# A change to a kernel

A Trainium2 kernel in Tile for eight cores. Each change is traced through the code before it is run; then its result is given, and at the end why.

## The inputs

From the reference program:

~~~python
D_MODEL = 1024
BATCH = 1
SEQ = 512
DEPTH = 2
GRID_W = 64
CTX_LEN = 256
N_MIXERS = 2
NORM_EPS = 1e-6
ATTN_HEADS = 16
ATTN_KV_HEADS = 4
HEAD_DIM = D_MODEL // ATTN_HEADS
ATTN_GROUP = ATTN_HEADS // ATTN_KV_HEADS
Q_WIDTH = ATTN_HEADS * HEAD_DIM
KV_WIDTH = ATTN_KV_HEADS * HEAD_DIM
QKV_WIDTH = Q_WIDTH + 2 * KV_WIDTH
AXIS_DIM = HEAD_DIM // 2
ROPE_THETA = 10000.0
Q_BLOCK = 128
HGRN_WIDTH = D_MODEL
HGRN_EXPAND = 128
HGRN_HEADS = HGRN_WIDTH // HGRN_EXPAND
HGRN_DK = HGRN_EXPAND
HGRN_DV = HGRN_WIDTH // HGRN_HEADS
HGRN_CHUNK = 64
FFN_HIDDEN = ((8 * D_MODEL // 3 + 255) // 256) * 256
N_ATTN_LAYERS = (DEPTH + 1) // 2
N_HGRN_LAYERS = DEPTH // 2
kernel_name = 'hybrid_gqa_hgrn2_adaln_prefix_dit'
_drawn_inputs = setup_float32
def setup_float32(seed: int = 0) -> dict:
    key = jax.random.key(0)
    ks = jax.random.split(key, 19)
    D = D_MODEL
    def nrm(k, shape, scale):
        return jax.random.normal(k, shape, jnp.float32) * scale
    return {
        'x': nrm(ks[0], (BATCH, SEQ, D), 1.0),
        'c': nrm(ks[1], (BATCH, D), 1.0),
        'ctx': nrm(ks[2], (BATCH, CTX_LEN, D), 1.0),
        'c_ctx': nrm(ks[3], (D,), 1.0),
        'ada_w': nrm(ks[4], (DEPTH, D, 6 * D), 0.5 * D ** -0.5),
        'ada_b': nrm(ks[5], (DEPTH, 6 * D), 0.02),
        'norm_mix_w': 1.0 + nrm(ks[6], (DEPTH, D), 0.05),
        'norm_ffn_w': 1.0 + nrm(ks[7], (DEPTH, D), 0.05),
        'attn_w_qkv': nrm(ks[8], (N_ATTN_LAYERS, D, QKV_WIDTH), D ** -0.5),
        'attn_q_norm': 1.0 + nrm(ks[9], (N_ATTN_LAYERS, HEAD_DIM), 0.05),
        'attn_k_norm': 1.0 + nrm(ks[10], (N_ATTN_LAYERS, HEAD_DIM), 0.05),
        'attn_w_o': nrm(ks[11], (N_ATTN_LAYERS, Q_WIDTH, D), Q_WIDTH ** -0.5),
        'hgrn_w_in': nrm(ks[12], (N_HGRN_LAYERS, D, 5 * HGRN_WIDTH), D ** -0.5),
        'hgrn_lb_logits': nrm(ks[13], (DEPTH, HGRN_WIDTH), 0.5),
        'hgrn_out_norm': 1.0 + nrm(ks[14], (N_HGRN_LAYERS, HGRN_WIDTH), 0.05),
        'hgrn_w_o': nrm(ks[15], (N_HGRN_LAYERS, HGRN_WIDTH, D), HGRN_WIDTH ** -0.5),
        'ffn_w_in': nrm(ks[16], (DEPTH, D, 2 * FFN_HIDDEN), D ** -0.5),
        'ffn_w_out': nrm(ks[17], (DEPTH, FFN_HIDDEN, D), FFN_HIDDEN ** -0.5),
        'final_norm_w': 1.0 + nrm(ks[18], (D,), 0.05),
    }
def setup_float32(seed=0):
    import zlib
    import numpy as np
    out = dict(_drawn_inputs(seed))
    spreads = {}
    factors = {'ctx': 3.822,
     'norm_mix_w': 3.68,
     'attn_q_norm': 8.0,
     'attn_k_norm': 8.0,
     'hgrn_out_norm': 7.002,
     'norm_ffn_w': 3.188}
    for name, (base, spread) in spreads.items():
        noise = np.random.default_rng([zlib.crc32(name.encode()), seed]).standard_normal(out[name].shape)
        drawn = base * np.exp(spread * noise) if base else spread * noise
        out[name] = __import__('jax').numpy.asarray(drawn.astype(out[name].dtype))
    for name, factor in factors.items():
        out[name] = (out[name] * factor).astype(out[name].dtype)
    return out
def setup_inputs():
    return {k: jnp.asarray(v).astype(jnp.bfloat16) for k, v in setup_float32(0).items()}
~~~

## The kernel

This version passes the check below. Parts that the changes do not touch are left out, as marked.

~~~python
import ml_dtypes
import numpy as np
import concourse.bass as bass
from concourse import mybir
BF = mybir.dt.bfloat16
F32 = mybir.dt.float32
FR = mybir.dt.float32r
U16 = mybir.dt.uint16
AF = mybir.ActivationFunctionType
OP = mybir.AluOpType
AX = mybir.AxisListType
G8 = [list(range(8))]
# ... lines 13 to 35 left out
def kernel(tc, ins, outs):
    nc = tc.nc
    V, A, P, T, S = nc.vector, nc.scalar, nc.gpsimd, nc.tensor, nc.sync
    out = outs[0]
    D = 1024
# ... lines 41 to 48 left out
    import contextlib
    es = contextlib.ExitStack()
    with es:
        W = es.enter_context(tc.sbuf_pool(name="w", bufs=1))
        K = es.enter_context(tc.sbuf_pool(name="k", bufs=1))
        X = es.enter_context(tc.sbuf_pool(name="x", bufs=2))
        PS = es.enter_context(tc.psum_pool(name="ps", bufs=4))
        PB = es.enter_context(tc.psum_pool(name="pb", bufs=2))
        def wt(shape, dt=BF, name=None, tag=None):
            return W.tile(shape, dt, name=name, tag=tag or name)
        def psb(name="mm"):
            return PS.tile([128, 512], F32, tag="mm", name=name)
        mod_all = [wt([128, 8, 12], F32, f"mod_all{l}") for l in range(2)]
        o0_all = [wt([128, 8, 256], BF, f"o0_all{p}") for p in range(3)]
        h1_all = [wt([128, 8, 260], BF, f"h1_all{p}") for p in range(3)]
# ... lines 64 to 69 stand in the diff
        sem_iter = iter(cc.sems)
        def gather(dst, src):
            sem = next(sem_iter)
            n = cc.remote_dma_broadcast_einops(dst[:], src, remote_sem=sem, repeat="R p f -> S p R f")
            cc.wait_inc(sem, n, acquire=[dst[:]])
        def alltoall(dst, src):
# ... lines 76 to 81 stand in the diff
        A.activation(epsd[:], epsd[:], AF.Exp)
        vrow1 = wt([16, 128], BF, "vrow1")
        A.dma_start(out=vrow1[0:8, :], in_=ins["c"][0, :].rearrange("(c p) -> c p", p=128))
        A.dma_start(out=vrow1[8:16, :], in_=ins["c_ctx"][:].rearrange("(c p) -> c p", p=128))
        identb = wt([128, 128], BF, "identb")
# ... lines 87 to 95 left out
        A.dma_start(out=vrow[32:44, :], in_=ins["ada_b"][:, :].rearrange("l (c p) -> (l c) p", p=128))
        P.dma_start(out=vrow[0:16, :], in_=ins["norm_mix_w"][:, :].rearrange("l (c p) -> (l c) p", p=128))
        P.dma_start(out=vrow[16:32, :], in_=ins["norm_ffn_w"][:, :].rearrange("l (c p) -> (l c) p", p=128))
        A.dma_start(out=vrow[44:52, :], in_=ins["hgrn_out_norm"][0, :].rearrange("(c p) -> c p", p=128))
        P.dma_start(out=vrow[52:60, :], in_=ins["final_norm_w"][:].rearrange("(c p) -> c p", p=128))
        P.dma_start(out=vrow[60:62, :], in_=ins["hgrn_lb_logits"][:, :])
        NV = 62
        xt = []
        mine0 = []
        def load_x(i):
            t = X.tile([128, D], BF, tag="t2k", bufs=7, name=f"x{i}")
# ... lines 107 to 113 left out
        wqkv = X.tile([128, 8, 256], BF, tag="send", name="wqkv")
# ... lines 115 to 122 left out
        A.dma_start(out=const[:], in_=const_d[:, :])
        identf = const[:, 0:128]
        rope = const[:, 128:512].rearrange("p (s i a c) -> p s i a c", s=3, i=4, a=2)
        qkw = wt([128, 2, 64], BF, "qkw")
        P.dma_start(out=qkw[:, 0, :], in_=ins["attn_q_norm"][0:1, :].partition_broadcast(128))
        P.dma_start(out=qkw[:, 1, :], in_=ins["attn_k_norm"][0:1, :].partition_broadcast(128))
        identr = wt([128, 128], FR, "identr")
# ... lines 130 to 132 left out
        def warm(n):
            ps = psb("ps_warm")
            for _ in range(n):
                T.matmul(ps[:], identb[:], wz[:], start=True, stop=True)
        wo0 = wt([128, 8, 128], BF, "wo0")
        hwi = wt([128, 8, 5, 128], BF, "hwi")
        wo1 = wt([128, 8, 128], BF, "wo1")
        fwi = [wt([128, 8, 2, 352], BF, "fwi0")]
        fwo = [wt([128, 3, D], BF, f"fwo{l}") for l in range(2)]
# ... lines 142 to 152 left out
        def load_group1():
            hold(wo0[0:1, 0, 0:1], mod_all[0][0:1, 0, 0:1])
            S.dma_start(out=wo0[:], in_=ins["attn_w_o"][0].rearrange("(c p) n -> p c n", p=128))
            load_ffn(0)
# ... lines 157 to 169 left out
        def rsq(dst, src, n):
            V.tensor_scalar(src, src, 1.0 / n, EPS, OP.mult, OP.add)
            P.tensor_tensor(dst, src, mhalf[:, 0:dst.shape[1]], OP.pow)
        pt = PS.tile([128, 96], BF, tag="mm", name="pt_c")
# ... lines 174 to 185 left out
        pv = PS.tile([128, 96], BF, tag="mm", name="pt_v")
        T.transpose(pv[:, 0:NV], vrow[0:NV, :], identb[0:NV, 0:NV])
# ... lines 188 to 192 left out
        onorm = vec[:, 44:52]
        fnorm = vec[:, 52:60]
        lbl = vec[:, 60:62]
        mods = []
        def mod_stage(l):
            ps = psb("ps_mod")
            for k in range(8):
                for j in range(6):
                    T.matmul(ps[:, 4 * j:4 * j + 4], adaw[l][:, k, j * 128:(j + 1) * 128],
                             sc[:, k].rearrange("p x l -> p (x l)"), start=k == 0 and j == 0, stop=k == 7, skip_group_check=True)
            mine = wt([128, 6, 2], F32, f"mod_mine{l}")
            psv = ps[:, 0:24].rearrange("p (j x l) -> p j x l", x=2, l=2)
            V.tensor_tensor(mine[:], psv[:, :, 0, :], adab[l].unsqueeze(2).to_broadcast([128, 6, 2]), OP.add)
# ... lines 206 to 224 stand in the diff
            g = wt([128, 2], F32, name)
            V.tensor_copy(g[:], src[:, bass.ds(vpid, 1), :].rearrange("p o l -> p (o l)"))
            return g
        def own_gate(l, at, name, f=1.0):
# ... lines 229 to 238 stand in the diff
        def transpose_x(p):
            for h in range(2):
                ps = PS.tile([128, 4, 256], BF, tag="mm", name="ps_xT")
                for c in range(4):
# ... lines 243 to 304 stand in the diff
        def qkv_mm(p):
            ps = psb("ps_qkv")
            n = 1 if p == 0 else 0
            for i in range(2):
                for k in range(8):
# ... lines 310 to 351 stand in the diff
                T.transpose(pq[:, 1, i, :], qk[:, i, 2:4, :].rearrange("p h d -> p (h d)"), identr[:])
            A.copy(qT[:, 256 * p:256 * p + 256], pq[:, 0].rearrange("p i n -> p (i n)").bitcast(F32))
            A.copy(kT[:, 256 * p:256 * p + 256], pq[:, 1].rearrange("p i n -> p (i n)").bitcast(F32))
        def attn_scores(i, h):
            ns = 2 if i < 2 else 6
            sl = slice(64 * h, 64 * h + 64)
            sc_ = PB.tile([128, 1024], F32, tag="sc", name="ps_sc")
            n = ns * 128
            for lo in range(0, n, 512):
                hi = min(n, lo + 512)
                T.matmul(sc_[:, lo:hi], qT[sl, i * 128:(i + 1) * 128], kT[sl, lo:hi], start=True, stop=True)
            st = X.tile([128, 4], F32, tag="ast", bufs=4, name="ast")
            V.tensor_reduce(st[:, 0:1], sc_[:, 0:n], AX.X, OP.max)
            V.tensor_scalar(st[:, 1:2], st[:, 0:1], -0.125, None, OP.mult)
            pr = X.tile([128, 768], BF, tag="t2k", bufs=7, name="prob")
# ... lines 367 to 401 stand in the diff
            V.tensor_copy(pay[:, 256:258], ps[:, 0:2])
            V.tensor_tensor(pay[:, 258:260], ps[:, 0:2], pay[:, 256:258], OP.subtract)
            gather(dst, pay[:])
        def proj_residual(src, wo, h, gate, n):
            ps = psb("ps_y")
            for k in range(8):
                T.matmul(ps[:, 0:n], wo[:, k, :], src(k), start=k == 0, stop=k == 7)
            V.scalar_tensor_tensor(h, ps[:, 0:n], gate, h, OP.mult, OP.add)
        def rstd_tok(hall):
            ss = X.tile([128, 2], F32, tag="rss", name="rss")
            V.tensor_reduce(ss[:], hall[:, :, 256:260].rearrange("p r (x i) -> p i r x", i=2), AX.XY, OP.add)
            rt = X.tile([128, 2], FR, tag="rst", bufs=6, name="rst")
            rsq(rt[:], ss[:], D)
            return rt
        def rstd_bcast(rt):
            ps = psb("ps_rb")
            for i in range(2):
                T.matmul(ps[:, i * 128:(i + 1) * 128], rt[:, i:i + 1].to_broadcast([128, 128]), identr[:], start=True, stop=True)
            rb = X.tile([128, 256], F32, tag="rb", name="rb")
            A.copy(rb[:], ps[:, 0:256])
            return rb
        HT = ((0, 128), (1, 128), (2, 96))
        def ffn_bias(l):
            shb = wt([128, 8, 2], BF, f"shb2_{l}")
            V.tensor_copy(shb[:], mods[l]["sh2"])
            ps = psb("ps_fb")
            for ht, m in HT:
                for au in range(2):
                    o = (ht * 2 + au) * 2
                    for k in range(8):
                        T.matmul(ps[0:m, o:o + 2], fwi[l][:, k, au, ht * 128:ht * 128 + m], shb[:, k, :], start=k == 0, stop=k == 7)
            fb = wt([128, 3, 2, 2], F32, f"fb{l}")
            V.tensor_copy(fb[:, 0:2].rearrange("p t a n -> p (t a n)"), ps[:, 0:8])
            V.tensor_copy(fb[0:96, 2].rearrange("p a n -> p (a n)"), ps[0:96, 8:12])
            fbh = wt([128, 3, 2], F32, f"fbh{l}")
# ... lines 437 to 480 stand in the diff
                T.matmul(ps[:, 0:256], identb[:], r[:, k, :], start=k == 0, stop=k == 7)
            V.scalar_tensor_tensor(h, ps[:, 0:256], gate, h, OP.mult, OP.add)
        def dump(n, ap):
            if DBG:
                DBG(nc, nc.sync, n, ap)
        def hp(p):
# ... lines 487 to 546 stand in the diff
        for j in range(4):
            for k in range(8):
                T.matmul(ps[:, 2 * j:2 * j + 2], hwi[:, k, j, :], shb1[:, k, :], start=k == 0, stop=k == 7)
        hb = wt([128, 4, 2], F32, "hb")
# ... lines 551 to 566 stand in the diff
        A.activation(lb[:, 0:1], lb[:, 0:1], AF.Exp)
        V.tensor_scalar(lb[:, 0:1], lb[:, 0:1], 1.0, None, OP.add)
        V.reciprocal(lb[:, 1:2], lb[:, 0:1])
        V.tensor_scalar(lb[:, 2:3], lb[:, 1:2], -1.0, 1.0, OP.mult, OP.add)
        V.tensor_scalar(lb[:, 2:3], lb[:, 2:3], 0.5, None, OP.mult)
        V.tensor_scalar(lb[:, 3:4], lb[:, 1:2], LB_FLOOR, lb[:, 2:3], OP.max, OP.add)
# ... lines 573 to 578 left out
        qgv = wt([128, 1792], BF, "qgv", tag="qkvh")
        qh, gh = qgv[:, 0:512], qgv[:, 512:1024]
        vh = qgv[:, 1024:1792].rearrange("p (j n) -> p j n", j=6)
        def hin(p):
# ... lines 583 to 593 stand in the diff
            V.tensor_tensor(tz[:], ps[:].rearrange("p (a t) -> p a t", a=2), rb2, OP.mult)
# ... lines 595 to 606 stand in the diff
                    for k in range(8):
                        T.matmul(ps[:, d * 256:(d + 1) * 256], hwi[:, k, d, :], hn[:, k, 0:256], start=k == 0, stop=k == 7)
                tq = X.tile([128, 2, 256], F32, tag="t2k", bufs=7, name="tq")
                V.tensor_tensor(tq[:], ps[:].rearrange("p (a t) -> p a t", a=2), rb2, OP.mult)
# ... lines 611 to 622 stand in the diff
        cx = cls[:, 1288:1548]
        for t in (cl[0], cl[1], cx):
            P.memset(t[:, 0:1], 0.0)
        def scan(dst, g, n):
            V.tensor_tensor_scan(dst, onesb[:, 0:1].to_broadcast([128, n]), g, 0.0, OP.mult, OP.add)
# ... lines 628 to 631 left out
        def refs(d, start, step, n):
            base = (256 if d == 0 else 0) + start
            return cl[d][:, base:base + (n - 1) * step + 1:step]
        npad = 0
        pads = {}
        for d in range(2):
            for B in (64, 32, 16):
                for r in ("q", "k"):
                    pads[d, B, r] = pad12[:, npad]
# ... lines 641 to 650 left out
        for d in range(2):
# ... lines 652 to 672 left out
                dd = X.tile([128, 512], F32, tag="t2k", bufs=7, name="dd")
# ... lines 674 to 693 left out
            dd = X.tile([128, 512], F32, tag="t2k", bufs=7, name="dd")
# ... lines 695 to 711 left out
            for j in range(4):
# ... lines 713 to 722 left out
                if (j % 2 == 0) == (d == 0):
                    o_ = j + 1 if d == 0 else j - 1
                    T.matmul(ps[:, o_ * 128:(o_ + 1) * 128], big[128][1][:, c], big[128][0][:, o_ * 128:(o_ + 1) * 128],
                             start=True, stop=True, skip_group_check=True)
                    lo, hi = min(lo, o_ * 128), max(hi, (o_ + 1) * 128)
                if (j < 2) == (d == 0):
                    t0 = 256 if d == 0 else 0
                    T.matmul(ps[:, t0:t0 + 256], big[256][1][:, c], big[256][0][:, t0:t0 + 256],
                             start=True, stop=True, skip_group_check=True)
                    lo, hi = min(lo, t0), max(hi, t0 + 256)
                (A.copy if j % 2 else V.tensor_copy)(arest[d][:, 2 + j, lo:hi], ps[:, lo:hi])
                av(vl(j), arest[d][:, 2 + j, lo:hi], lo, hi)
        oq = X.tile([128, 512], BF, tag="h1k", bufs=10, name="oq")
        A.activation(oq[:], po[:, 0:512], AF.Square)
        ps = psb("ps_oss")
        for j in range(4):
            T.matmul(ps[:, j:j + 1], oq[:, j * 128:(j + 1) * 128], onesb[:, 0:1], start=True, stop=True)
        oss = wt([128, 4], F32, "oss")
        ort = wt([128, 4], FR, "ort")
        V.tensor_scalar(oss[:], ps[:, 0:4], 4.0 / 128.0, 4.0 * EPS, OP.mult, OP.add)
        P.tensor_tensor(ort[:], oss[:], mhalf[:, 0:4], OP.pow)
        ps = psb("ps_orb")
        for j in range(4):
            T.matmul(ps[:, j * 128:(j + 1) * 128], ort[:, j:j + 1].to_broadcast([128, 128]), identr[:], start=True, stop=True)
        orr = X.tile([128, 512], F32, tag="t2k", bufs=7, name="orr")
        V.scalar_tensor_tensor(orr[:], gh, 1.0, ps[:], OP.add, OP.mult)
        opay = X.tile([128, 512], BF, tag="h1k", bufs=10, name="opay1")
# ... lines 750 to 772 stand in the diff
                for c in range(8):
                    T.transpose(ps[:, c, :], fin_all[p][:, c, i * 128:(i + 1) * 128], identb[:])
                ot = X.tile([128, D], BF, tag="t2k", bufs=7, name="ot")
                if i:
                    A.activation(ot[:], ps[:].rearrange("p c n -> p (c n)"), AF.Copy, scale=rt[:, i:i + 1].bitcast(F32))
                else:
# ... lines 779 to 781 stand in the diff
~~~

## The check

Each version is built for the chip and then run in the instruction-level simulator with its race detector on. The run must end, and the outputs must be finite and agree with the reference within bounds. A version can fail by a data race, a semaphore race, a deadlock, NaN or inf, wrong values, a read of memory that it has not written, or a refusal by the build. The simulator fills memory that was never written with NaN and refuses most reads of bytes that still belong to an earlier tile. Tile gives a tile its slot at its first write; tiles of one tag take their slots in the order in which the code first writes them, while other ready work may be reordered; a deadlock over slots is found when the kernel is built.

## Change 1, to the kernel above

~~~diff
--- before.py
+++ after.py
@@ -64,6 +64,7 @@
         r0 = [wt([128, 8, 256], BF, f"r0_{p}") for p in range(3)]
         h2_all, h3_all, fin_all, r1, o1_all = h1_all, h1_all, h1_all, r0, o0_all
         every = mod_all + o0_all + h1_all + r0
+        order = contextlib.ExitStack()
         cc = es.enter_context(
             tc.collective(replica_groups=G8, shared_outs=[t[:] for t in every], sems=26)
         )
@@ -76,6 +77,7 @@
             sem = next(sem_iter)
             n = cc.remote_dma_broadcast_einops(dst[:], src, remote_sem=sem, rearrange="R p S f -> S p R f")
             cc.wait_inc(sem, n, acquire=[dst[:]])
+        order.enter_context(tc.manual_schedule())
         pid = S.partition_id()
         epsd = wt([128, 1], F32, "epsd")
         V.memset(epsd[:], 0.0)
@@ -206,19 +208,19 @@
             V.tensor_tensor(mine[:], mine[:], psv[:, :, 1, :], OP.add)
             if l == 0:
                 mine0.append(mine)
-                P.tensor_copy(wqkv[0:1, 0, 128:129], mine[0:1, 0, 0:1])
+                V.tensor_copy(wqkv[0:1, 0, 128:129], mine[0:1, 0, 0:1])
                 load_wq(128, (pid // 2) * 64 + 1024, 64)
                 load_wq(192, (pid // 2) * 64 + 1280, 64)
                 for i in range(3, 6):
                     load_x(i)
             gather(mod_all[l], mine[:].rearrange("p j l -> p (j l)"))
+        def mod_use(l):
             m = mod_all[l][:].rearrange("p r (j l) -> p (r j) l", l=2)
             s1 = wt([128, 8, 2], F32, f"s1_{l}")
             s2 = wt([128, 8, 2], F32, f"s2_{l}")
             for dst, at, w in ((s1, 8, nmix[l]), (s2, 32, nffn[l])):
                 V.scalar_tensor_tensor(dst[:], m[:, at:at + 8, :], 1.0, w.unsqueeze(2).to_broadcast([128, 8, 2]), OP.add, OP.mult)
             mods.append(dict(s1=s1, s2=s2, sh1=m[:, 0:8, :], sh2=m[:, 24:32, :], m=m))
-        mod_stage(0)
         vpid = V.partition_id()
         ppid = P.partition_id()
         def own(src, name):
@@ -229,10 +231,6 @@
             g = wt([128, 2], F32, name)
             V.tensor_scalar(g[:], mods[l]["m"][:, bass.ds(vpid + at, 1), :].rearrange("p o l -> p (o l)"), f, None, OP.mult)
             return g
-        g1 = [own_gate(0, 16, "g1_0")]
-        g2 = [own_gate(0, 40, "g2_0", 0.5)]
-        s2o = [own(mods[0]["s2"], "s2o_0")]
-        load_group1()
         xT = wt([128, 8, 768], FR, "xT", tag="big2")
         ssx = wt([128, 6], F32, "ssx")
         rsx = wt([128, 6], F32, "rsx")
@@ -243,62 +241,56 @@
                     for i in range(2):
                         T.transpose(ps[:, c, i * 128:(i + 1) * 128], xt[2 * p + i][:, (4 * h + c) * 128:(4 * h + c + 1) * 128], identb[:])
                 (V.tensor_copy if h else A.copy)(xT[:, 4 * h:4 * h + 4, 256 * p:256 * p + 256], ps[:])
-        def sum_x(i, after=None):
+        def sum_x(i):
             junk = X.tile([128, D], BF, tag="junk", bufs=1, name="junk")
-            if after is not None:
-                V.tensor_copy(junk[0:1, 0:1], after.bitcast(F32))
-            if i < 5:
-                A.activation(junk[:], xt[i][:], AF.Square, accum_out=ssx[:, i:i + 1])
-            else:
-                V.scalar_tensor_tensor(junk[:], xt[i][:], 1.0, xt[i][:], OP.mult, OP.mult, accum_out=ssx[:, i:i + 1])
+            A.activation(junk[:], xt[i][:], AF.Square, accum_out=ssx[:, i:i + 1])
+        csw = wt([128, 2, 6, 2, 64], F32, "csw", tag="big3")
+        cw, sw = csw[:, 0], csw[:, 1]
+        def rope_weights():
+            for h in range(2):
+                w = qkw[:, h, :]
+                V.tensor_copy(cw[:, 0:2, h, :], w.unsqueeze(1).to_broadcast([128, 2, 64]))
+                wv = w.rearrange("p (a b c) -> p a b c", a=2, b=2)
+                for b in range(2):
+                    cv = cw[:, 2:6, h, :].rearrange("p i (a b c) -> p i a b c", a=2, b=2)[:, :, :, b, :]
+                    sv = sw[:, 2:6, h, :].rearrange("p i (a b c) -> p i a b c", a=2, b=2)[:, :, :, b, :]
+                    V.tensor_tensor(cv, rope[:, 0], wv[:, :, b, :].unsqueeze(1).to_broadcast([128, 4, 2, 16]), OP.mult)
+                    V.tensor_tensor(sv, rope[:, 1 + b], wv[:, :, 1 - b, :].unsqueeze(1).to_broadcast([128, 4, 2, 16]), OP.mult)
+        wr = [wt([128, 8, 256], FR, "wqkr0", tag="qkvh"), wt([128, 8, 256], FR, "wqkr1", tag="fwi1")]
+        def scale_w(n):
+            for c in range(8):
+                if c % 3 == 1:
+                    A.activation(wr[n][:, c, :], wqkv[:, c, :], AF.Copy, scale=mods[0]["s1"][:, c, n:n + 1])
+                else:
+                    V.tensor_scalar(wr[n][:, c, :], wqkv[:, c, :], mods[0]["s1"][:, c, n:n + 1], None, OP.mult)
+        mod_stage(0)
         transpose_x(0)
+        rope_weights()
         for i in range(3):
             sum_x(i)
         rsq(rsx[:, 0:2], ssx[:, 0:2], D)
-        csw = wt([128, 2, 6, 2, 64], F32, "csw", tag="big3")
-        cw, sw = csw[:, 0], csw[:, 1]
-        V.tensor_copy(cw[0:1, 0, 0, 0:1], mine0[0][0:1, 0, 0:1])
-        for h in range(2):
-            w = qkw[:, h, :]
-            V.tensor_copy(cw[:, 0:2, h, :], w.unsqueeze(1).to_broadcast([128, 2, 64]))
-            wv = w.rearrange("p (a b c) -> p a b c", a=2, b=2)
-            for b in range(2):
-                cv = cw[:, 2:6, h, :].rearrange("p i (a b c) -> p i a b c", a=2, b=2)[:, :, :, b, :]
-                sv = sw[:, 2:6, h, :].rearrange("p i (a b c) -> p i a b c", a=2, b=2)[:, :, :, b, :]
-                V.tensor_tensor(cv, rope[:, 0], wv[:, :, b, :].unsqueeze(1).to_broadcast([128, 4, 2, 16]), OP.mult)
-                V.tensor_tensor(sv, rope[:, 1 + b], wv[:, :, 1 - b, :].unsqueeze(1).to_broadcast([128, 4, 2, 16]), OP.mult)
-        warm(6)
-        transpose_x(1)
-        transpose_x(2)
-        warm(4)
+        warm(8)
+        mod_use(0)
         m0 = mods[0]
-        wr = [wt([128, 8, 256], FR, "wqkr0", tag="qkvh"), wt([128, 8, 256], FR, "wqkr1", tag="fwi1")]
         sh4 = wt([128, 8, 4], BF, "sh4")
         V.tensor_copy(sh4[:, :, 0:2], m0["sh1"])
         V.tensor_tensor(sh4[:, :, 2:4], m0["sh1"], sh4[:, :, 0:2], OP.subtract)
         ps = psb("ps_b4")
         for k in range(8):
             T.matmul(ps[0:4, 0:256], sh4[:, k, :], wqkv[:, k, :], start=k == 0, stop=k == 7)
+        scale_w(1)
         br = wt([4, 256], FR, "br")
         A.copy(br[:], ps[0:4, 0:256])
-        for n in (1, 0):
-            for c in range(8):
-                if c % 3 == 1:
-                    A.activation(wr[n][:, c, :], wqkv[:, c, :], AF.Copy, scale=m0["s1"][:, c, n:n + 1])
-                else:
-                    V.tensor_scalar(wr[n][:, c, :], wqkv[:, c, :], m0["s1"][:, c, n:n + 1], None, OP.mult)
-        ps = psb("ps_bb")
+        transpose_x(1)
+        scale_w(0)
+        psb_ = psb("ps_bb")
         for n in range(2):
             for x in range(2):
-                T.matmul(ps[:, n * 256:(n + 1) * 256], identr[0:4, 2 * x + n:2 * x + n + 1].to_broadcast([4, 128]), br[:], start=x == 0, stop=x == 1)
+                T.matmul(psb_[:, n * 256:(n + 1) * 256], identr[0:4, 2 * x + n:2 * x + n + 1].to_broadcast([4, 128]), br[:], start=x == 0, stop=x == 1)
         bbc = wt([128, 2, 256], F32, "bbc")
-        A.copy(bbc[:].rearrange("p n c -> p (n c)"), ps[:])
-        for i in range(3, 6):
-            sum_x(i, wr[0][0:1, 6, 0:1])
-            if i % 2:
-                rsq(rsx[:, i - 1:i + 1], ssx[:, i - 1:i + 1], D)
+        A.copy(bbc[:].rearrange("p n c -> p (n c)"), psb_[:])
+        load_group1()
         hT = wt([128, 768], F32, "hT")
-        P.tensor_copy(hT[:], xT[:, bass.ds(ppid, 1), :].rearrange("p o t -> p (o t)").bitcast(F32))
         qT = wt([128, 768], FR, "qT")
         kT = wt([128, 768], FR, "kT")
         vv = wt([128, 6, 64], BF, "vv")
@@ -310,42 +302,42 @@
                     t0 = (2 * p + i) * 128
                     T.matmul(ps[:, i * 256:(i + 1) * 256], xT[:, k, t0:t0 + 128], wr[n][:, k, :], start=k == 0, stop=k == 7)
             return ps
-        def qkv_piece(p, ps):
+        def qkv_a(p, ps):
             n = 1 if p == 0 else 0
             r = X.tile([128, 2, 256], F32, tag="t2k", bufs=7, name="qkv")
             for i in range(2):
                 V.scalar_tensor_tensor(r[:, i, :], ps[:, i * 256:(i + 1) * 256], rsx[:, 2 * p + i:2 * p + i + 1], bbc[:, n, :], OP.mult, OP.add)
-            P.tensor_copy(vv[:, 2 * p:2 * p + 2, :], r[:, :, 192:256])
             sq = X.tile([128, 2, 192], BF, tag="junk", bufs=1, name="qsq")
             ss = X.tile([128, 6], F32, tag="qss", name="qss")
             for i in range(2):
                 for h in range(3):
                     A.activation(sq[:, i, 64 * h:64 * h + 64], r[:, i, 64 * h:64 * h + 64], AF.Square, accum_out=ss[:, 3 * i + h:3 * i + h + 1])
-            rsq(ss[:], ss[:], 64)
             t1 = X.tile([128, 2, 192], F32, tag="t2k", bufs=7, name="qt1")
-            t2 = X.tile([128, 2, 192], F32, tag="t2k", bufs=7, name="qt2")
             tl = slice(2 * p, 2 * p + 2)
             V.tensor_tensor(t1[:, :, 0:128].rearrange("p i (h d) -> p i h d", h=2), r[:, :, 0:128].rearrange("p i (h d) -> p i h d", h=2),
                             cw[:, tl, 0, :].unsqueeze(2).to_broadcast([128, 2, 2, 64]), OP.mult)
             V.tensor_tensor(t1[:, :, 128:192], r[:, :, 128:192], cw[:, tl, 1, :], OP.mult)
             if p:
+                t2 = X.tile([128, 2, 192], F32, tag="t2k", bufs=7, name="qt2")
                 for i in range(2):
-                    for h, hn_, eng in ((0, 2, V if i else P), (2, 1, P)):
+                    for h, hn_, eng in ((0, 2, V if i else P), (2, 1, V)):
                         ov = t2[:, i, 64 * h:64 * (h + hn_)].rearrange("p (h a b c) -> p h a b c", h=hn_, a=2, b=2)
                         iv = r[:, i, 64 * h:64 * (h + hn_)].rearrange("p (h a b c) -> p h a b c", h=hn_, a=2, b=2)
                         for b in range(2):
                             sv = sw[:, 2 * p + i, 1 if h == 2 else 0, :].rearrange("p (a b c) -> p a b c", a=2, b=2)[:, :, b, :]
                             eng.tensor_tensor(ov[:, :, :, b, :], iv[:, :, :, 1 - b, :], sv.unsqueeze(1).to_broadcast([128, hn_, 2, 16]), OP.mult)
+            rsq(ss[:], ss[:], 64)
+            P.tensor_copy(vv[:, 2 * p:2 * p + 2, :], r[:, :, 192:256])
+            if p:
                 V.tensor_tensor(t1[:], t1[:], t2[:], OP.add)
+            return t1, ss
+        def qkv_b(p, t1, ss):
             qk = X.tile([128, 2, 4, 64], FR, tag="t2k", bufs=7, name="qk")
-            t1v = t1[:].rearrange("p i (h d) -> p (i h) d", h=3)
             V.tensor_tensor(qk[:, 0, 0:3, :], t1[:, 0, :].rearrange("p (h d) -> p h d", h=3),
                             ss[:, 0:3].unsqueeze(2).to_broadcast([128, 3, 64]), OP.mult)
-            for h in range(3):
-                A.activation(qk[:, 1, h, :], t1[:, 1, 64 * h:64 * h + 64], AF.Copy, scale=ss[:, 3 + h:4 + h])
+            V.tensor_tensor(qk[:, 1, 0:3, :], t1[:, 1, :].rearrange("p (h d) -> p h d", h=3),
+                            ss[:, 3:6].unsqueeze(2).to_broadcast([128, 3, 64]), OP.mult)
             V.tensor_copy(qk[:, :, 3, :], qk[:, :, 2, :].bitcast(F32))
-            return qk
-        def qk_T(p, qk):
             pq = PS.tile([128, 2, 2, 128], FR, tag="mm", name="ps_qkT")
             for i in range(2):
                 T.transpose(pq[:, 0, i, :], qk[:, i, 0:2, :].rearrange("p h d -> p (h d)"), identr[:])
@@ -367,35 +359,42 @@
             A.activation(pr[:, 0:n], sc_[:, 0:n], AF.Exp, bias=st[:, 1:2], scale=0.125, accum_out=st[:, 2:3])
             return st, pr
         attn_o = {}
-        def attn_out(i, h, st, pr):
+        def attn_tr(i, h, st, pr):
             ns = 2 if i < 2 else 6
             n = ns * 128
-            if h == 0:
-                attn_o[i] = X.tile([128, 128], BF, tag="o_tm", name="o_tm")
-                if i % 2 == 0:
-                    attn_o["pay"] = X.tile([128, 256], BF, tag="opay", name="opay")
-            o, pay = attn_o[i], attn_o["pay"]
             pT = PS.tile([128, 768], BF, tag="mm", name="ps_pT")
             for j in range(ns):
                 T.transpose(pT[:, j * 128:(j + 1) * 128], pr[:, j * 128:(j + 1) * 128], identb[:])
             pb = X.tile([128, 768], BF, tag="t2k", bufs=7, name="probT")
             (A.copy if h else V.tensor_copy)(pb[:, 0:n], pT[:, 0:n])
             V.reciprocal(st[:, 3:4], st[:, 2:3])
+            return i, h, st, pb
+        def attn_pv(i, h, st, pb):
+            ns = 2 if i < 2 else 6
+            if h == 0:
+                attn_o[i] = X.tile([128, 128], BF, tag="o_tm", name="o_tm")
+                if i % 2 == 0:
+                    attn_o["pay"] = X.tile([128, 256], BF, tag="opay", name="opay")
+            o, pay = attn_o[i], attn_o["pay"]
             po = psb("ps_o")
             for j in range(ns):
                 T.matmul(po[:, 0:64], pb[:, j * 128:(j + 1) * 128], vv[:, j, :], start=j == 0, stop=j == ns - 1)
             V.tensor_scalar(o[:, 64 * h:64 * h + 64], po[:, 0:64], st[:, 3:4], None, OP.mult)
+        def attn_oT(i, h):
             if h == 1:
+                o, pay = attn_o[i], attn_o["pay"]
                 pT2 = PS.tile([128, 128], BF, tag="mm", name="ps_oT")
                 T.transpose(pT2[:], o[:], identb[:])
                 A.copy(pay[:, (i % 2) * 128:(i % 2) * 128 + 128], pT2[:])
                 if i % 2:
                     gather(o0_all[i // 2], pay[:])
-        def payload(h, dst, s):
+        def payload_a(h, s):
             pay = X.tile([128, 260], BF, tag="pay", name="pay")
             sq = X.tile([128, 256], BF, tag="psq", name="psq")
             A.activation(sq[:], h, AF.Square)
             V.tensor_scalar(pay[:, 0:256], h, s, None, OP.mult)
+            return pay, sq
+        def payload_b(pay, sq, dst):
             ps = psb("ps_ss")
             for i in range(2):
                 T.matmul(ps[:, i:i + 1], sq[:, i * 128:(i + 1) * 128], onesb[:, 0:1], start=True, stop=True)
@@ -437,44 +436,53 @@
             V.tensor_scalar(fbh[:, 0:2], fb[:, 0:2, 0, :], 0.5, None, OP.mult)
             V.tensor_scalar(fbh[0:96, 2], fb[0:96, 2, 0, :], 0.5, None, OP.mult)
             return fb, fbh
-        def ffn_piece(l, hall, fbs, n, dst):
-            fb, fbh = fbs
-            act = X.tile([128, 3, 256], BF, tag="act", name="act")
-            rb = None
-            for ht, m in HT:
-                ps = psb("ps_ff")
-                for au in range(2):
+        class Ffn:
+            def __init__(self, l, hall, fbs, n, dst):
+                self.l, self.hall, self.fbs, self.n, self.dst = l, hall, fbs, n, dst
+                self.ps, self.au, self.tt, self.ab = {}, {}, {}, {}
+                self.actt = self.sendt = None
+            def rs(self):
+                self.rt = rstd_tok(self.hall)
+            def rb(self):
+                self.rbt = rstd_bcast(self.rt)
+            def mm(self, ht, aus=(0, 1)):
+                m = HT[ht][1]
+                if 0 in aus:
+                    self.ps[ht] = psb("ps_ff")
+                for au in aus:
                     for k in range(8):
-                        T.matmul(ps[0:m, au * 256:(au + 1) * 256], fwi[l][:, k, au, ht * 128:ht * 128 + m], hall[:, k, 0:256],
-                                 start=k == 0, stop=k == 7)
-                if rb is None:
-                    rb = rstd_bcast(rstd_tok(hall))
+                        T.matmul(self.ps[ht][0:m, au * 256:(au + 1) * 256], fwi[self.l][:, k, au, ht * 128:ht * 128 + m],
+                                 self.hall[:, k, 0:256], start=k == 0, stop=k == 7)
+            def post_a(self, ht):
+                m = HT[ht][1]
+                fb, fbh = self.fbs
+                n = self.n
                 au_ = X.tile([128, 2, 256], F32, tag="t2k", bufs=7, name="au")
-                V.tensor_tensor(au_[0:m], ps[0:m, :].rearrange("p (a t) -> p a t", a=2),
-                                rb[0:m, :].unsqueeze(1).to_broadcast([m, 2, 256]), OP.mult)
+                V.tensor_tensor(au_[0:m], self.ps[ht][0:m, :].rearrange("p (a t) -> p a t", a=2),
+                                self.rbt[0:m, :].unsqueeze(1).to_broadcast([m, 2, 256]), OP.mult)
                 ab = X.tile([128, 256], BF, tag="silu", bufs=4, name="ab")
                 tt = X.tile([128, 256], BF, tag="silu", bufs=4, name="tt")
                 A.activation(tt[0:m, :], au_[0:m, 0, :], AF.Tanh, scale=0.5, bias=fbh[0:m, ht, n:n + 1])
                 A.activation(ab[0:m, :], au_[0:m, 0, :], AF.Identity, bias=fb[0:m, ht, 0, n:n + 1])
+                self.au[ht], self.tt[ht], self.ab[ht] = au_, tt, ab
+            def post_b(self, ht):
+                m = HT[ht][1]
+                tt, ab, au_ = self.tt[ht], self.ab[ht], self.au[ht]
+                if self.actt is None:
+                    self.actt = X.tile([128, 3, 256], BF, tag="act", name="act")
                 V.scalar_tensor_tensor(tt[0:m, :], tt[0:m, :], 1.0, ab[0:m, :], OP.add, OP.mult)
-                V.scalar_tensor_tensor(act[0:m, ht, :], au_[0:m, 1, :], fb[0:m, ht, 1, n:n + 1], tt[0:m, :], OP.add, OP.mult)
-                yield
-            send = X.tile([128, 8, 256], BF, tag="send", name="send")
-            for c in range(0, 8, 2):
+                V.scalar_tensor_tensor(self.actt[0:m, ht, :], au_[0:m, 1, :], self.fbs[0][0:m, ht, 1, self.n:self.n + 1], tt[0:m, :], OP.add, OP.mult)
+            def out(self, c):
+                if self.sendt is None:
+                    self.sendt = X.tile([128, 8, 256], BF, tag="send", name="send")
                 ps = psb("ps_fo")
                 for d in range(2):
                     for ht, m in HT:
-                        T.matmul(ps[:, d * 256:(d + 1) * 256], fwo[l][0:m, ht, (c + d) * 128:(c + d + 1) * 128], act[0:m, ht, :],
-                                 start=ht == 0, stop=ht == 2)
-                cp = A.copy if (c // 2) % 2 else V.tensor_copy
-                cp(send[:, c:c + 2, :].rearrange("p c n -> p (c n)"), ps[:])
-                if c < 6:
-                    yield
-            alltoall(dst, send[:])
-        def run(gen, n=99):
-            for _ in range(n):
-                if next(gen, "end") == "end":
-                    return
+                        T.matmul(ps[:, d * 256:(d + 1) * 256], fwo[self.l][0:m, ht, (2 * c + d) * 128:(2 * c + d + 1) * 128],
+                                 self.actt[0:m, ht, :], start=ht == 0, stop=ht == 2)
+                (A.copy if c % 2 else V.tensor_copy)(self.sendt[:, 2 * c:2 * c + 2, :].rearrange("p c n -> p (c n)"), ps[:])
+                if c == 3:
+                    alltoall(self.dst, self.sendt[:])
         def ffn_sum(r, h, gate):
             ps = psb("ps_rs")
             for k in range(8):
@@ -487,60 +495,129 @@
             return hT[:, 256 * p:256 * p + 256]
         def gl(p):
             return 1 if p == 0 else 0
-        def wo_stage0(p):
+        stash = {}
+        def wo_a0(p):
             proj_residual(lambda k: o0_all[p][:, k, :], wo0, hp(p), g1[0][:, gl(p):gl(p) + 1], 256)
-            payload(hp(p), h1_all[p], s2o[0][:, gl(p):gl(p) + 1])
-        def sum_stage0(p):
+            stash["w", p] = payload_a(hp(p), s2o[0][:, gl(p):gl(p) + 1])
+        def wo_b0(p):
+            payload_b(*stash["w", p], h1_all[p])
+        def sum_a0(p):
             ffn_sum(r0[p], hp(p), g2[0][:, gl(p):gl(p) + 1])
-            payload(hp(p), h2_all[p], s1o[:, gl(p):gl(p) + 1])
-        pss = [qkv_mm(p) for p in range(3)]
+            stash["s", p] = payload_a(hp(p), s1o[:, gl(p):gl(p) + 1])
+        def sum_b0(p):
+            payload_b(*stash["s", p], h2_all[p])
+        pss = [qkv_mm(0), qkv_mm(1)]
+        transpose_x(2)
+        sum_x(3)
+        qa = [qkv_a(0, pss[0])]
+        sum_x(4)
+        sum_x(5)
+        pss.append(qkv_mm(2))
+        for p in (1, 2):
+            rsq(rsx[:, 2 * p:2 * p + 2], ssx[:, 2 * p:2 * p + 2], D)
+        qa.append(qkv_a(1, pss[1]))
+        qkv_b(0, *qa[0])
+        g1 = [own_gate(0, 16, "g1_0")]
+        g2 = [own_gate(0, 40, "g2_0", 0.5)]
+        s2o = [own(mods[0]["s2"], "s2o_0")]
+        qa.append(qkv_a(2, pss[2]))
+        qkv_b(1, *qa[1])
         fb0 = ffn_bias(0)
-        qks = [qkv_piece(0, pss[0])]
-        for p in range(3):
-            if p < 2:
-                qks.append(qkv_piece(p + 1, pss[p + 1]))
-            qk_T(p, qks[p])
         hold(adaw[1][0:1, 0, 0:1], vv[0:1, 0, 0:1])
         load_group2()
+        P.tensor_copy(hT[:], xT[:, bass.ds(ppid, 1), :].rearrange("p o t -> p (o t)").bitcast(F32))
+        F = [Ffn(0, h1_all[p], fb0, gl(p), r0[p]) for p in range(3)]
+        units = [(i, h) for i in range(6) for h in range(2)]
+        nu = len(units)
+        sc_st, tr_st = {}, {}
+        def mod1():
+            mod_use(1)
+            g1.append(own_gate(1, 16, "g1_1"))
+            g2.append(own_gate(1, 40, "g2_1", 0.5))
+            s2o.append(own(mods[1]["s2"], "s2o_1"))
+            return own(mods[1]["s1"], "s1o_1")
+        for step in range(nu + 3):
+            if step == 4:
+                qkv_b(2, *qa[2])
+            if step < nu:
+                sc_st[step] = attn_scores(*units[step])
+            if 2 <= step < nu + 2:
+                attn_pv(*tr_st[step - 2])
+            if 1 <= step <= nu:
+                tr_st[step - 1] = attn_tr(*units[step - 1], *sc_st[step - 1])
+            if 3 <= step:
+                attn_oT(*units[step - 3])
+            if step == 8:
+                wo_a0(0)
+            if step == 9:
+                wo_b0(0)
+                mod_stage(1)
+            if step == 11:
+                F[0].rs()
+                F[0].mm(0, (0,))
+            if step == 12:
+                F[0].mm(0, (1,))
+                F[0].rb()
+                s1o = mod1()
+                m1 = mods[1]
+            if step == 13:
+                wo_a0(1)
+                F[0].mm(1)
+                F[0].post_a(0)
+            if step == 14:
+                wo_b0(1)
+        fno = wt([128, 1], F32, "fno")
+        V.tensor_copy(fno[:], fnorm[:, bass.ds(vpid, 1)])
+        F[0].mm(2)
+        F[0].post_a(1)
+        F[0].post_b(0)
+        F[0].post_a(2)
+        F[0].post_b(1)
+        F[0].post_b(2)
+        F[1].rs()
+        F[1].mm(0)
+        F[0].out(0)
+        F[0].out(1)
+        wo_a0(2)
+        F[0].out(2)
+        F[0].out(3)
+        wo_b0(2)
         ap2 = wt([128, 24, 512], BF, "arest_pads", tag="big2")
         arest = [ap2[:, 6 * d:6 * d + 6] for d in range(2)]
         pad12 = ap2[:, 12:24]
-        f0 = [ffn_piece(0, h1_all[p], fb0, gl(p), r0[p]) for p in range(3)]
-        units = [(i, h) for i in range(6) for h in range(2)]
-        prev = None
-        for step, u in enumerate(units + [None]):
-            cur = u and (*u, *attn_scores(*u))
-            if prev:
-                attn_out(*prev)
-            prev = cur
-            if step == 5:
-                mod_stage(1)
-                m1 = mods[1]
-                g1.append(own_gate(1, 16, "g1_1"))
-                g2.append(own_gate(1, 40, "g2_1", 0.5))
-                s1o = own(m1["s1"], "s1o_1")
-                s2o.append(own(m1["s2"], "s2o_1"))
-                fno = wt([128, 1], F32, "fno")
-                V.tensor_copy(fno[:], fnorm[:, bass.ds(vpid, 1)])
-            if step == 6:
-                wo_stage0(0)
-            if step in (9, 10):
-                run(f0[0], 1)
-            if step == 11:
-                wo_stage0(1)
-        run(f0[0])
-        for i in range(12):
+        adiag = [wt([128, 512], BF, f"adiag{d}", tag="qT" if d == 0 else "kT") for d in range(2)]
+        F[1].rb()
+        F[1].mm(1)
+        F[1].post_a(0)
+        for i in range(6):
             P.memset(pad12[:, i, :], 0.0)
-        adiag = [wt([128, 512], BF, f"adiag{d}", tag="qT" if d == 0 else "kT") for d in range(2)]
+        F[1].mm(2)
+        F[1].post_a(1)
+        F[1].post_b(0)
+        F[1].post_a(2)
+        F[1].post_b(1)
+        F[1].post_b(2)
+        F[2].rs()
+        F[2].mm(0)
+        F[1].out(0)
+        sum_a0(0)
+        F[1].out(1)
+        F[1].out(2)
+        sum_b0(0)
+        F[1].out(3)
+        F[2].rb()
+        F[2].mm(1)
+        F[2].post_a(0)
+        F[2].mm(2)
+        F[2].post_a(1)
+        F[2].post_b(0)
+        F[2].post_a(2)
+        F[2].post_b(1)
+        F[2].post_b(2)
+        for i in range(6, 12):
+            P.memset(pad12[:, i, :], 0.0)
         for d in range(2):
             P.memset(adiag[d][:], 0.0)
-        for k in range(8):
-            P.tensor_scalar(wo1[:, k, :], wo1[:, k, :], onorm[:, k:k + 1], None, OP.mult)
-        wo_stage0(2)
-        dump("hmid0", hT[:])
-        run(f0[1], 3)
-        sum_stage0(0)
-        run(f0[1])
         shb1 = wt([128, 8, 2], BF, "shb1")
         V.tensor_copy(shb1[:], m1["sh1"])
         ps = psb("ps_hb")
@@ -551,16 +628,20 @@
         hbh = wt([128, 4, 2], F32, "hbh")
         V.tensor_copy(hb[:].rearrange("p j n -> p (j n)"), ps[:, 0:8])
         V.tensor_scalar(hbh[:].rearrange("p j n -> p (j n)"), ps[:, 0:8], 0.5, None, OP.mult)
+        F[2].out(0)
+        sum_a0(1)
+        F[2].out(1)
+        F[2].out(2)
+        sum_b0(1)
+        F[2].out(3)
         ps = psb("ps_vb")
         for n in range(2):
             for k in range(8):
                 T.matmul(ps[:, n * 128:(n + 1) * 128], shb1[:, k, n:n + 1].to_broadcast([128, 128]), hwi[:, k, 4, :], start=k == 0, stop=k == 7)
         bv = wt([128, 2, 128], F32, "bv")
         V.tensor_copy(bv[:].rearrange("p n c -> p (n c)"), ps[:, 0:256])
-        run(f0[2], 3)
-        sum_stage0(1)
-        run(f0[2])
-        dump("hend0", hT[:])
+        for k in range(8):
+            P.tensor_scalar(wo1[:, k, :], wo1[:, k, :], onorm[:, k:k + 1], None, OP.mult)
         lb = wt([128, 5], F32, "lb")
         V.tensor_tensor(lb[:, 0:1], lbl[:, 0:1], lbl[:, 1:2], OP.subtract)
         V.tensor_scalar(lb[:, 0:1], lb[:, 0:1], 80.0, None, OP.min)
@@ -583,11 +664,15 @@
             n = gl(p)
             hn = h2_all[p]
             t0 = 256 * p
+            rt = rstd_tok(hn)
             ps = psb("ps_z")
             for d in range(2):
                 for k in range(8):
                     T.matmul(ps[:, d * 256:(d + 1) * 256], hwi[:, k, 2 + d, :], hn[:, k, 0:256], start=k == 0, stop=k == 7)
-            rt = rstd_tok(hn)
+            psv = psb("ps_v")
+            for i in range(2):
+                for k in range(8):
+                    T.matmul(psv[:, i * 128:(i + 1) * 128], hn[:, k, i * 128:(i + 1) * 128], hwi[:, k, 4, :], start=k == 0, stop=k == 7)
             rb = rstd_bcast(rt)
             rb2 = rb[:].unsqueeze(1).to_broadcast([128, 2, 256])
             tz = X.tile([128, 2, 256], F32, tag="t2k", bufs=7, name="tz")
@@ -595,12 +680,8 @@
             for d in range(2):
                 A.activation(sg[d][:, t0:t0 + 256], tz[:, d, :], AF.Tanh, scale=0.5, bias=hbh[:, 2 + d, n:n + 1])
                 V.tensor_scalar(kk[d][:, t0:t0 + 256], sg[d][:, t0:t0 + 256], noml, oml, OP.mult, OP.add)
-            ps = psb("ps_v")
             for i in range(2):
-                for k in range(8):
-                    T.matmul(ps[:, i * 128:(i + 1) * 128], hn[:, k, i * 128:(i + 1) * 128], hwi[:, k, 4, :], start=k == 0, stop=k == 7)
-            for i in range(2):
-                V.scalar_tensor_tensor(vh[:, 2 * p + i, :], ps[:, i * 128:(i + 1) * 128], rt[:, i:i + 1].bitcast(F32), bv[:, n, :], OP.mult, OP.add)
+                V.scalar_tensor_tensor(vh[:, 2 * p + i, :], psv[:, i * 128:(i + 1) * 128], rt[:, i:i + 1].bitcast(F32), bv[:, n, :], OP.mult, OP.add)
             if p > 0:
                 ps = psb("ps_qg")
                 for d in range(2):
@@ -611,12 +692,15 @@
                 A.activation(qh[:, t0 - 256:t0], tq[:, 0, :], AF.Identity, bias=hb[:, 0, n:n + 1])
                 A.activation(gh[:, t0 - 256:t0], tq[:, 1, :], AF.Tanh, scale=0.5, bias=hbh[:, 1, n:n + 1])
         hin(0)
-        sum_stage0(2)
+        sum_a0(2)
+        warm(4)
+        sum_b0(2)
         hin(1)
         hin(2)
         fwi.append(wt([128, 8, 2, 352], BF, "fwi1"))
         hold(fwi[1][0:1, 0, 0, 0:1], qh[0:1, 511:512])
         load_ffn(1)
+        order.close()
         A.activation(sgw[:, 2:4, :].rearrange("p d t -> p (d t)"), sgw[:, 0:2, :].rearrange("p d t -> p (d t)"), AF.Ln, scale=oml, bias=lbf)
         cls = wt([128, 1552], F32, "cls", tag="big3")
         cl = [cls[:, 0:772], cls[:, 772:1288]]
@@ -750,23 +834,52 @@
         V.tensor_tensor(opay[:], po[:, 0:512], orr[:], OP.mult)
         for p in range(2):
             gather(o1_all[p], opay[:, 256 * p:256 * p + 256])
+        order.enter_context(tc.manual_schedule())
+        fb1 = ffn_bias(1)
+        G = [Ffn(1, h3_all[p], fb1, 0, r1[p]) for p in range(2)]
+        pays = []
         for p in range(2):
             proj_residual(lambda k: o1_all[p][:, k, :], wo1, hp(p + 1), g1[1][:, 0:1], 256)
-            payload(hp(p + 1), h3_all[p], s2o[1][:, 0:1])
+            pays.append(payload_a(hp(p + 1), s2o[1][:, 0:1]))
+            if p:
+                warm(2)
+            payload_b(*pays[p], h3_all[p])
         dump("hmid1", hT[:])
-        fb1 = ffn_bias(1)
-        f1 = [ffn_piece(1, h3_all[p], fb1, 0, r1[p]) for p in range(2)]
-        def sum_stage1(p):
+        def sum_a1(p):
             ffn_sum(r1[p], hp(p + 1), g2[1][:, 0:1])
-            payload(hp(p + 1), fin_all[p], fno[:, 0:1])
-        run(f1[0])
-        run(f1[1], 3)
-        sum_stage1(0)
-        run(f1[1])
+            stash["t", p] = payload_a(hp(p + 1), fno[:, 0:1])
+        def sum_b1(p):
+            payload_b(*stash["t", p], fin_all[p])
+        warm(8)
+        for g in G:
+            g.rs()
+            g.mm(0)
+            if g is G[1]:
+                for c in range(4):
+                    G[0].out(c)
+            g.rb()
+            g.mm(1)
+            g.post_a(0)
+            g.mm(2)
+            g.post_a(1)
+            g.post_b(0)
+            g.post_a(2)
+            g.post_b(1)
+            g.post_b(2)
+        warm(2)
+        sum_a1(0)
+        G[1].out(0)
+        G[1].out(1)
+        sum_b1(0)
+        G[1].out(2)
+        G[1].out(3)
         dump("hend1", hT[:])
         for p in range(2):
             if p:
-                sum_stage1(1)
+                sum_a1(1)
+                warm(2)
+                sum_b1(1)
+                warm(6)
             rt = rstd_tok(fin_all[p])
             for i in range(2):
                 ps = PS.tile([128, 8, 128], BF, tag="mm", name="ps_fT")
@@ -779,3 +892,4 @@
                     V.tensor_scalar(ot[:], ps[:].rearrange("p c n -> p (c n)"), rt[:, i:i + 1].bitcast(F32), None, OP.mult)
                 t0 = 256 * p + 128 * i
                 S.dma_start(out=out[0, t0:t0 + 128, :], in_=ot[:])
+        order.close()
~~~

### Trace

1. Hunks in order.
   - A manual schedule is entered before `pid = S.partition_id()`, closed before the `AF.Ln` line, and entered again for layer 1.
   - `mod_stage` loses its tail to `mod_use`. One `P.tensor_copy` into `wqkv` becomes a V copy.
   - `g1`, `g2`, `s2o` and `load_group1` move later. `sum_x` loses its V branch; `rope_weights` and `scale_w` become functions.
   - `qkv_piece` and `qk_T` become `qkv_a` and `qkv_b` (tags `t2k`, `junk`, `qss`, `mm`).
   - `attn_out` becomes `attn_tr`, `attn_pv` and `attn_oT` (tags `mm`, `t2k`, `o_tm`, `opay`, `ast`).
   - `payload` becomes `payload_a` and `payload_b`. `ffn_piece` becomes class `Ffn` (`mm`, `silu`, `act`, `send`, `rb`).
   - The main sequence is a software pipeline over `range(nu + 3)`, nu = 12. `hin` takes its PSUM tile `ps_v`, now bound to `psv`, earlier, beside `ps_z`. Layer 1 is re-ordered in the same style.

2. Is a name read before it is bound by the moved code? `scale_w` reads `mods[0]`; `mod_use(0)` runs before `scale_w(1)`. `own_gate(0, ...)` and `own(mods[0]["s2"], ...)` run after it as well. `s1o` is bound at step 12 by `s1o = mod1()`, and its first use is `sum_a0(0)`, after the loop. `g1[0]` and `s2o[0]` are bound before step 8, where `wo_a0(0)` reads them. `hT` is filled by `P.tensor_copy(hT[:], ...)` before the loop, so `hp(0)` has its bytes. These names are in order.

3. PSUM tag `mm` has four slots (`bufs=4`), and `sc` takes 2 × 4 KiB, i.e. four banks, eight in all. Can program order ask for a fifth live `mm` tile? After `qkv_mm(0), qkv_mm(1)` two are held; `transpose_x(2)` adds two, each with its copy right behind: peak four. `qkv_a(0)` then frees one, `qkv_mm(2)` brings the count to two, `qkv_a(1)` frees another. In the loop, `ps_ff` for ht 0 is opened at step 11 and read by `post_a(0)` at step 13; beside it stand single short tiles (`ps_o`, `ps_pT`, `ps_oT`, `ps_rb`, `ps_y`) and `ps_ff` for ht 1. That peak stays within four. In `hin`, `ps_z`, `psv` and `ps_rb` make three, and `ps_qg` comes after the earlier readers.

4. Tag `t2k` has seven slots, and six `x` tiles are live at first. `qkv_a(0)` writes `r` and `t1`. By then x0 to x3 have had both their readers (`transpose_x` and `sum_x(0..3)`); x4 and x5 still await `sum_x(4)` and `sum_x(5)`. That makes four live. `qkv_a(1)` adds three after x4 and x5 are done. In the loop the live ones are `pr` of two steps, `pb`, and the `t1` of p = 2 until `qkv_b(2)` at step 4: under seven, with slots taken from the free ones. `qss` has two: ss0 is last read in `qkv_b(0)`, which precedes `qkv_a(2)`. `junk` has one, whose users are each finished before the next writer. No slot cycle appears.

5. `ast` has four slots: `st` of unit u is written at step u and last read by `attn_pv` at step u+2, so at most three live. `o_tm` has two: `attn_o[i]` is created at step 2i+2 and last read at step 2i+4, while `attn_o[i+1]` is created at step 2i+4. Two live, enough. `silu` has four: `post_a(0)` and `post_a(1)` take four, and `post_b(0)` comes before `post_a(2)`.

6. The `opay` buffer is not keyed by i: `attn_o["pay"] = X.tile([128, 256], BF, tag="opay", name="opay")` replaces the entry whenever `attn_pv` runs with h = 0 and i even. `attn_oT` fetches it again: `o, pay = attn_o[i], attn_o["pay"]`. Does the pipeline lag keep the pair i, i+1 on one tile? The order inside a step is scores(step), pv(step−2), tr(step−1), oT(step−3).
   - Step 2: pv of unit 0 = (0,0) creates tile A.
   - Step 4: pv of unit 2 = (1,0), i odd, no new tile. oT of unit 1 = (0,1) copies into A[:, 0:128].
   - Step 5: pv of unit 3 = (1,1). oT of unit 2 has h = 0 and does nothing.
   - Step 6: pv of unit 4 = (2,0), i even, so `attn_o["pay"]` becomes tile B. Then oT of unit 3 = (1,1) reads the entry and gets B. It writes `pay[:, 128:256]` of B and, since i % 2 is 1, executes `gather(o0_all[0], pay[:])`.

7. Who writes B[:, 0:128] before that gather? The only writer is `A.copy(pay[:, (i % 2) * 128:...])` with i = 2, which is oT of unit 5 at step 8. The gather at step 6 has the whole of `pay[:]` as its source, 256 columns on 128 partitions. So half of the source is unwritten in this tile. A still holds the right first half, but nothing reads it. In the code before, `attn_out` did creation and use for one unit in one call, so (1,1) was finished before (2,0) replaced the entry; the split lost that.

8. Is B possibly A's slot, with finite bytes in it? The printed pools give `X` two buffers. A's last accessor is the copy at step 4, so A can be free when B is first written at step 6. Either B takes the other slot, whose bytes were never written, or A's old slot, whose bytes belong to an earlier tile. Both are reads the check does not allow.

9. The same recurs at step 10: pv of unit 8 = (4,0) makes tile C, and oT of unit 7 = (3,1) gathers `o0_all[1]` from C with C[:, 0:128] unwritten. The last pair is sound: unit 9 = (4,1) writes C[:, 0:128] at step 12, unit 11 = (5,1) writes the other half at step 14, and no replacement lies between.

10. Remaining places, briefly. Is the reuse of `h1_all` as `h2_all` ordered across cores? `sum_b0(0)` sends only after `ffn_sum(r0[0], ...)`, and `r0[0]` arrives from every core's `F[0].out(3)`, which follows that core's reads of `h1_all[0]`. The new P and V operands in `qkv_a` are SBUF tiles, so no GpSimd operand touches PSUM. The bodies of `hold`, `load_group1` and `load_group2` are left out; no verdict rests on them.

11. Weighing: no build-time slot cycle was found, so the run should reach step 6. There the gather of `o0_all[0]` reads half a tile that nothing has written, on every schedule, because the Python name is bound wrongly. If the bytes were merely passed on as NaN they would reach `proj_residual` and show as NaN, but the cause and first event is the unwritten read. The forecast is a failure by that read.

Verdict before the run: it reads memory that it has not written, or goes out of bounds (chance of passing: 3 in 100).

### Result

The version read memory that it had not written, or went out of bounds.

~~~text
concourse.bass_interp.WorkerFailure: Worker process crashed during simulation: 1 (exit code 1), 2 (exit code 1), 3 (exit code 1), 4 (exit code 1), 5 (exit code 1), 6 (exit code 1), 7 (exit code 1), 8 (exit code 1)
Worker 1 raised RuntimeError: Attempt to read data for sbuf tensor opay_754 (id: 115) accessed memory that's partially uninitialized
(The other workers' errors are in this exception's `raised`, and on stderr.)
~~~

## Trying a fix

Steps 6 to 9 found it: `opay_754`, reported partially uninitialized by worker 1, is the replacement payload tile, gathered with its first half unwritten. A repair must keep each pair's tile across the lag, so the dictionary key gains `i // 2` at creation and in `attn_oT`.

~~~diff
--- before.py
+++ after.py
@@ -375,6 +375,6 @@
                 attn_o[i] = X.tile([128, 128], BF, tag="o_tm", name="o_tm")
                 if i % 2 == 0:
-                    attn_o["pay"] = X.tile([128, 256], BF, tag="opay", name="opay")
-            o, pay = attn_o[i], attn_o["pay"]
+                    attn_o["pay", i // 2] = X.tile([128, 256], BF, tag="opay", name="opay")
+            o = attn_o[i]
             po = psb("ps_o")
             for j in range(ns):
@@ -383,5 +383,5 @@
         def attn_oT(i, h):
             if h == 1:
-                o, pay = attn_o[i], attn_o["pay"]
+                o, pay = attn_o[i], attn_o["pay", i // 2]
                 pT2 = PS.tile([128, 128], BF, tag="mm", name="ps_oT")
                 T.transpose(pT2[:], o[:], identb[:])
~~~

Both copies of a pair now fill the tile that its gather sends, at steps 4 and 6, 8 and 10, 12 and 14. First writes fall at steps 4, 8 and 12, each after the previous pair's gather, so two `opay` slots suffice and no space is added. The remaining risk is a fault in the later pipeline or layer 1 that this early stop hid; the printed slot counts and buffer reuse show none. Chance of passing: 88 in 100.

The patched version passed the check.

The run confirms the keyed entry: each send now takes the tile that holds both halves, and no second fault showed. The patched version was not run on a chip. The patch cures the fault and gives up nothing of the pipeline: the lags, the two `opay` buffers and the order of instructions stay. Dropping the unused `pay` in `attn_pv` changes nothing. By the printed lines, creating the tile in `attn_oT`, when `i` is even, would mend it as well; that was not run.

## Why change 1 failed

The rule comes from the code: a send takes the tile that the name holds when the line is traced. Before the change one `attn_out` call did all of a unit's work on the tile, up to the send, so (1,1) ended before (2,0) rebound the entry. By the code a chip would send to all eight cores whatever the slot holds in columns 0:128 (not run).

The trace in hindsight. The forecast was right. Steps 6 and 7 decided it, and their counts hold on recounting.

Step 4's "In the loop the live ones are `pr` of two steps, `pb`, and the `t1` of p = 2" is incomplete: `qk` joins at step 4 and `au` at step 13, both on `t2k`. The total still stays under seven.

Step 8's two cases (fresh slot or reused one) need not be told apart, as both are reads the check does not allow. The repeat in step 9 is a real second instance, and the same key removes it from the patched version. The slot counts of steps 3 to 5 and the buffer reuse of step 10 fit that version's pass. Step 10 left `hold` and the loaders open, but it is wrong that the body of `load_group1` is left out: its first lines are printed (a `hold`, the load of `wo0`, `load_ffn(0)`). Step 1's tag list for `Ffn` also omits `t2k`, which `au` uses.

To carry over. When one function is split into stages run at different lags of a software pipeline, check every shared dictionary entry or variable: list the step that rebinds it and the last step that fetches it, and see that the fetch still gets its own tile.
